# A change to a kernel

A Trainium2 kernel in raw Bass. Each change is traced through the code before it is run; then its result is given, and at the end why.

## The inputs

From the reference program:

~~~python
D_MODEL = 1024
BATCH = 1
SEQ = 2048
DEPTH = 1
DEC_BATCH = 8
DEC_SEQ = 16
PAST_LEN = 256
CHUNK = 64
CONV_WIDTH = 4
RMS_EPS = 1e-6
MIX_WIDTH = D_MODEL
LRU_WIDTH = MIX_WIDTH // 4
LRU_BLOCKS = 4
LRU_BLOCK = LRU_WIDTH // LRU_BLOCKS
LRU_C = 8.0
SSD_INNER = MIX_WIDTH // 4
SSD_HEAD_DIM = 64
SSD_HEADS = SSD_INNER // SSD_HEAD_DIM
SSD_GROUPS = 2
SSD_STATE = 128
SSD_CONV_DIM = SSD_INNER + 2 * SSD_GROUPS * SSD_STATE
GDN_WIDTH = MIX_WIDTH // 4
GDN_HEAD_DIM = 64
GDN_HEADS = GDN_WIDTH // GDN_HEAD_DIM
GDN_CONV_DIM = 3 * GDN_WIDTH
S5_WIDTH = MIX_WIDTH - LRU_WIDTH - SSD_INNER - GDN_WIDTH
S5_GROUP_CH = 16
S5_GROUPS = S5_WIDTH // S5_GROUP_CH
S5_STATE = 64
MEM_TOKENS = 256
MEM_HEADS = 4
MEM_HEAD_DIM = D_MODEL // MEM_HEADS
FFN_HIDDEN = ((8 * D_MODEL + 3 * 256 - 1) // (3 * 256)) * 256
IN_SIZES = (LRU_WIDTH, LRU_WIDTH, SSD_INNER, SSD_CONV_DIM, SSD_HEADS,
            GDN_CONV_DIM, GDN_WIDTH, GDN_HEADS, GDN_HEADS, S5_WIDTH)
IN_COLS = sum(IN_SIZES)
~~~

The reference program's inputs, by name, type and shape:

~~~text
x_prompt: float32 [1, 2048, 1024]
x_sample: float32 [8, 16, 1024]
mem_prompt: float32 [1, 256, 1024]
state_lru_h: float32 [1, 8, 256]
cache_lru_conv: float32 [1, 8, 3, 256]
state_ssd: float32 [1, 8, 4, 64, 128]
cache_ssd_conv: float32 [1, 8, 3, 768]
state_gdn: float32 [1, 8, 4, 64, 64]
cache_gdn_conv: float32 [1, 8, 3, 768]
state_s5_re: float32 [1, 8, 16, 64]
state_s5_im: float32 [1, 8, 16, 64]
cache_mem_k: float32 [1, 8, 256, 4, 256]
cache_mem_v: float32 [1, 8, 256, 4, 256]
norm_mix_g: float32 [1, 1024]
w_in: float32 [1, 1024, 2828]
w_out: float32 [1, 1024, 1024]
lru_conv_w: float32 [1, 4, 256]
lru_conv_b: float32 [1, 256]
lru_w_r: float32 [1, 4, 64, 64]
lru_b_r: float32 [1, 256]
lru_w_i: float32 [1, 4, 64, 64]
lru_b_i: float32 [1, 256]
lru_lambda: float32 [1, 256]
ssd_conv_w: float32 [1, 4, 768]
ssd_conv_b: float32 [1, 768]
ssd_dt_bias: float32 [1, 4]
ssd_a_log: float32 [1, 4]
ssd_d: float32 [1, 4]
ssd_norm_g: float32 [1, 256]
gdn_conv_w: float32 [1, 4, 768]
gdn_dt_bias: float32 [1, 4]
gdn_a_log: float32 [1, 4]
gdn_norm_g: float32 [1, 64]
s5_a_re: float32 [1, 16, 64]
s5_a_im: float32 [1, 16, 64]
s5_log_dt: float32 [1, 16]
s5_b_re: float32 [1, 16, 64, 16]
s5_b_im: float32 [1, 16, 64, 16]
s5_c_re: float32 [1, 16, 16, 64]
s5_c_im: float32 [1, 16, 16, 64]
s5_d: float32 [1, 256]
s5_w_glu: float32 [1, 256, 256]
s5_b_glu: float32 [1, 256]
norm_mem_g: float32 [1, 1024]
norm_cross_g: float32 [1, 1024]
w_cq: float32 [1, 1024, 1024]
w_ck: float32 [1, 1024, 1024]
w_cv: float32 [1, 1024, 1024]
w_co: float32 [1, 1024, 1024]
norm_ffn_g: float32 [1, 1024]
w_ffn_gate: float32 [1, 1024, 2816]
w_ffn_up: float32 [1, 1024, 2816]
w_ffn_down: float32 [1, 2816, 1024]
norm_final_g: float32 [1024]
~~~

## The kernel

This version passes the check below. Parts that the changes do not touch are left out, as marked.

~~~python
from contextlib import ExitStack
import numpy as np
import concourse.bass as bass
from concourse import mybir
F32 = mybir.dt.float32
F32R = mybir.dt.float32r
ACT = mybir.ActivationFunctionType
ALU = mybir.AluOpType
AX_X = mybir.AxisListType.X
P = 128
D = 1024
KD = D // P
PROMPT, SEQS, SEQ_LEN = 2048, 8, 16
TOKENS = PROMPT + SEQS * SEQ_LEN
TILES = TOKENS // P
PASSES = ((0, 6), (6, 12), (12, 17))
# ... lines 17 to 24 left out
N_CONV = 14
# ... lines 26 to 66 left out
class Loop:
    def __init__(self, eng, times, counts):
        self.eng, self.times, self.counts = eng, times, counts
    def __enter__(self):
        self.cm = self.eng.Fori(0, self.times)
        i = self.cm.__enter__()
        for c, per in self.counts:
            c.begin(i, per)
        return i
    def __exit__(self, *a):
        r = self.cm.__exit__(*a)
        if a[0] is None:
            for c, _ in self.counts:
                c.end(self.times)
        return r
# ... lines 82 to 84 left out
def program(nc, t):
    ctx = ExitStack()
    with ctx:
# ... lines 88 to 90 left out
        def sem(name):
            return ctx.enter_context(nc.semaphore(name))
        banks = ctx.enter_context(nc.psum_tensor("banks", [P, 8, 512], F32))
# ... lines 94 to 103 left out
        eps = sb(ctx, "eps", [P, 1])
# ... lines 105 to 146 left out
        with ExitStack() as st:
# ... lines 148 to 150 left out
            for name, cols in dict(
# ... lines 152 to 156 left out
                    p3=1024, p4=1024, s5y=256, s5t=256, ych=1024, tmp8=128, tk=8 * 64, decay5=8 * P, c5=4 * 64,
# ... lines 158 to 167 left out
        y_dram = nc.dram_tensor("y_dram", [P, KD, TOKENS], F32, kind="Internal").ap()
# ... lines 169 to 198 left out
        class Counts:
# ... lines 200 to 226 left out
            def meet(self):
                self.eng.drain().then_inc(meet_s, 1)
                self.eng.wait_ge(meet_s, self.met.next())
        def load_a(eng, c, slot, src):
# ... lines 231 to 235 left out
            eng.dma_start(a_raw[:], src).then_inc(a_loaded, 16)
        def split_hi_a(eng, c, slot):
# ... lines 238 to 240 left out
            eng.activation(a_hi[slot][:], a_raw[:], ACT.Copy).then_inc(a_hi_s[slot], 1)
        def split_lo_a(eng, c, slot):
            eng.wait_ge(a_hi_s[slot], c.a_hi[slot].next())
            eng.tensor_tensor(a_lo[slot][:], a_raw[:], a_hi[slot][:].bitcast(F32),
                              ALU.subtract).then_inc(a_lo_s[slot], 1)
        def load_b(eng, c, src):
            c.b_lo.next()
            eng.wait_ge(b_lo_s, c.b_lo.value(1))
            eng.dma_start(b_raw[:], src).then_inc(b_loaded, 16)
        def split_hi_b(eng, c):
# ... lines 251 to 253 left out
            eng.activation(b_hi[:], b_raw[:], ACT.Copy).then_inc(b_hi_s, 1)
        def split_lo_b(eng, c):
            eng.wait_ge(b_hi_s, c.b_hi.next())
            eng.tensor_tensor(b_lo[:], b_raw[:], b_hi[:].bitcast(F32), ALU.subtract).then_inc(b_lo_s, 1)
# ... lines 258 to 332 left out
        def pe_attend(eng, c, p, slot, grp):
# ... lines 334 to 346 left out
            def turn(i):
                b = 6 + i % 2
                eng.wait_ge(p_done, c.p.next())
                bank_for(eng, c, b)
                for mt in range(2):
                    last = eng.transpose(banks[:, b, mt * P:mt * P + P], pr[:, i % 2, mt * P:mt * P + P], ident[:])
                last.then_inc(full_s[b], 1)
# ... lines 354 to 358 left out
            sample = p == len(PASSES) - 1
# ... lines 360 to 451 left out
        def act_norm(eng, c, grp, need, final=False):
            for g, (c0, n) in enumerate(grp):
# ... lines 454 to 464 left out
                eng.activation(rms[:, 0:n], banks[:, 4, 0:n], ACT.Sqrt, bias=eps[:], scale=1.0 / D).then_inc(rms_done, 1)
# ... lines 466 to 468 left out
                for k in range(KD):
                    eng.wait_ge(hf_done, c.hf.next())
                    eng.activation(hh[:, k, c0:c0 + n], hf[:, k % 2, 0:n], ACT.Copy).then_inc(hh_done, 1)
# ... lines 472 to 478 left out
        def sums_by_rows(c, grp, sets):
            c.summed.n += sets * KD * len(grp)
            base = c.summed.n - KD * len(grp)
            return [[base + g * KD + k + 1 for k in range(KD)] for g in range(len(grp))]
        def sums_by_columns(c, grp):
            c.summed.n += 4 * 2 * len(grp)
            base = c.summed.n - 2 * len(grp)
            return [[base + 2 * g + 2] * KD for g in range(len(grp))]
        def act_out_columns(eng, c, slot, grp):
            eng.wait_ge(stage_stored[slot], c.stage_stored[slot].value())
            c.stage_stored[slot].n += 1
            for g, (c0, n) in enumerate(grp):
                for mt in range(2):
                    b = 2 * g + mt
                    bank_in(eng, c, b)
                    eng.activation(stage[slot][:, mt, c0:c0 + n], banks[:, b, 0:n], ACT.Copy).then_inc(free_s[b], 1)
            eng.drain().then_inc(stage_full[slot], 1)
        def act_out_tokens(eng, c, slot, tiles):
# ... lines 497 to 499 left out
            for i in range(tiles):
                bank_in(eng, c, i % 4)
                eng.activation(out[:, i * 256:i * 256 + 256], banks[:, i % 4, 0:256], ACT.Copy).then_inc(free_s[i % 4], 1)
# ... lines 503 to 516 left out
        def act_stage_a(eng, c, p):
# ... lines 518 to 523 left out
            eng.activation(ws_hi[:].rearrange("p k c -> p (k c)"), ws[:], ACT.Copy).then_inc(ws_hi_done, 1)
# ... lines 525 to 534 left out
        def act_attend(eng, c, p, slot, grp):
            q, pt = stage[0], stage[1]
            nt = prompt_tiles(p)
            sample = p == len(PASSES) - 1
# ... lines 539 to 544 left out
            def turned(i):
                bank_in(eng, c, 6 + i % 2)
                out = pt[:, :, i * P:i * P + P]
                eng.activation(out, banks[:, 6 + i % 2, 0:MEM].rearrange("p (a b) -> p a b", a=2),
                               ACT.Copy).then_inc(free_s[6 + i % 2], 1)
# ... lines 550 to 555 left out
            if sample:
                skip(c.full, [4, 5, 6, 7])
                eng.wait_ge(p_max, c.p_max.next())
                eng.activation(prs[0:SEQ_LEN], prs[0:SEQ_LEN], ACT.Exp).then_inc(p_exp, 1)
                bank_in(eng, c, 4)
                eng.activation(prs_t[:].rearrange("p a b c -> p (a b c)"), banks[:, 4, 0:SEQS * 2 * SEQ_LEN],
                               ACT.Copy).then_inc(free_s[4], 1)
            eng.drain().then_inc(pt_done, 1)
        def act_stage_b(eng, c, p):
# ... lines 565 to 569 left out
            for g, (c0, n) in enumerate(grp):
                for k in range(KD):
                    eng.activation(hh[:, k, c0:c0 + n], x[:, k, c0:c0 + n], ACT.Copy).then_inc(hh_done, 1)
# ... lines 573 to 597 left out
            def gate():
                for g, (c0, n) in enumerate(grp):
                    for mt in range(2):
# ... lines 601 to 604 left out
                        eng.activation(stage[0][:, mt, c0:c0 + n], banks[:, b, 0:n], ACT.Silu).then_inc(free_s[b], 1)
                    eng.drain().then_inc(gate_done, 1)
                skip(c.full, banks_of_columns(grp))
            def up():
                for g, (c0, n) in enumerate(grp):
                    eng.wait_ge(up_done, c.up.next())
                    eng.activation(g_hi[:, :, c0:c0 + n], stage[0][:, :, c0:c0 + n], ACT.Copy).then_inc(g_hi_done, 1)
# ... lines 612 to 631 left out
        def dve_norm(eng, c, grp, gain, final=False):
# ... lines 633 to 671 left out
        def dve_stage_a(eng, c, p):
# ... lines 673 to 675 left out
            eng.tensor_tensor(ws_lo[:].rearrange("p k c -> p (k c)"), ws[:],
                              ws_hi[:].rearrange("p k c -> p (k c)").bitcast(F32), ALU.subtract).then_inc(ws_lo_done, 1)
# ... lines 678 to 720 left out
        def dve_stage_b(eng, c, p):
            grp = groups(p)
            for g, (c0, n) in enumerate(grp):
                for k in range(KD):
                    eng.wait_ge(hh_done, c.hh.next())
                    eng.tensor_tensor(hl[:, k, c0:c0 + n], x[:, k, c0:c0 + n], hh[:, k, c0:c0 + n].bitcast(F32),
                                      ALU.subtract).then_inc(hl_done, 1)
# ... lines 728 to 732 left out
            for h in range(HEADS):
                skip(c.full, banks_of_columns(grp))
                dve_attend(eng, c, p, grp)
                for g, (c0, n) in enumerate(grp):
                    eng.wait_ge(g_hi_done, c.g_hi.next())
                    for e in range(2):
                        b = 2 * g + e
                        bank_in(eng, c, b)
                        eng.tensor_tensor(g_lo[:, e, c0:c0 + n], banks[:, b, 0:n], g_hi[:, e, c0:c0 + n].bitcast(F32),
                                          ALU.subtract).then_inc(free_s[b], 1)
# ... lines 743 to 763 left out
        def pool_norm(eng, c, grp):
            for g, (c0, n) in enumerate(grp):
                for k in range(KD):
                    eng.wait_ge(hh_done, c.hh.next())
                    eng.tensor_tensor(hl[:, k, c0:c0 + n], hf[:, k % 2, 0:n], hh[:, k, c0:c0 + n].bitcast(F32),
                                      ALU.subtract).then_inc(hl_done, 1)
# ... lines 770 to 783 left out
        def pool_stage_b(eng, c, p):
# ... lines 785 to 797 left out
            def up():
                for g, (c0, n) in enumerate(grp):
                    eng.wait_ge(g_hi_done, c.g_hi.next())
                    eng.tensor_tensor(g_lo[:, :, c0:c0 + n], stage[0][:, :, c0:c0 + n],
                                      g_hi[:, :, c0:c0 + n].bitcast(F32), ALU.subtract).then_inc(g_lo_done, 1)
# ... lines 803 to 812 left out
        def sp_stage_kv(eng, c):
            eng.dma_start(x[:, :, 0:MEM], t["mem_t"]).then_inc(x_loaded, 16)
            def store(n):
# ... lines 816 to 821 left out
                else:
                    j = (n - 4) * 256
                    dst = t["p_mem_v"].rearrange("(t p) e -> p t e", p=P)[:, :, j:j + 256]
                    src = stage[slot][:].rearrange("p a b -> p (a b)")[:, 0:512].rearrange("p (t e) -> p t e", t=2)
                    eng.dma_start(dst, src).then_inc(stage_stored[slot], 16)
# ... lines 827 to 834 left out
        def sp_stage_a(eng, c, p):
            t0, nt = PASSES[p][0] * P, PASSES[p][1] - PASSES[p][0]
            n = nt * P
            eng.dma_start(x[:, :, 0:n], t["x_t"][:, :, t0:t0 + n]).then_inc(x_loaded, 16)
# ... lines 839 to 841 left out
            def store(i, slot, tokens=None):
                eng.wait_ge(stage_full[slot], c.stage[slot].next())
                c.stage_stored[slot].n += 1
                if tokens is None:
                    dst = u_dram[:, bass.ds(i * 2, 2), 3 + t0:3 + t0 + n]
                    src = stage[slot][:, :, 0:n]
                else:
                    dst = z_dram[t0:t0 + n, tokens * 256:tokens * 256 + 256].rearrange("(t p) c -> p t c", p=P)
                    src = stage[slot][:].rearrange("p a b -> p (a b)")[:, 0:nt * 256].rearrange("p (t c) -> p t c", t=nt)
                eng.dma_start(dst, src).then_inc(stage_stored[slot], 16)
# ... lines 852 to 861 left out
        def sp_stage_b(eng, c, p):
            t0, nt = PASSES[p][0] * P, PASSES[p][1] - PASSES[p][0]
            n = nt * P
            sample = p == len(PASSES) - 1
            eng.wait_ge(ms["y_out"], 1 + 16 * PASSES[p][1])
            eng.dma_start(x[:, :, 0:n], y_dram[:, :, t0:t0 + n]).then_inc(y_loaded, 16)
# ... lines 868 to 874 left out
            eng.dma_start(x[:, :, 0:n], t["x_t"][:, :, t0:t0 + n]).then_inc(x_loaded, 16)
# ... lines 876 to 896 left out
            with Loop(eng, ROUNDS - 1, [(x, 1) for x in c.a_lo] + [(c.b_lo, 1)]) as i:
                for s in range(2):
                    load_a(eng, c, s, t["w_a"][bass.ds(i * 2 + (10 + s), 1)].rearrange("a p n -> p (a n)"))
                load_b(eng, c, t["w_b"][bass.ds(i + 5, 1)].rearrange("a p n -> p (a n)"))
            eng.wait_ge(out_ready, p + 1)
            eng.dma_start(t["y_t"][:, :, t0:t0 + n], x[:, :, 0:n]).then_inc(out_stored, 16)
            eng.wait_ge(out_stored, 16 * (p + 1))
        per_chunk = dict(
            u_in=1, z_in=1, turned=3, turned_sb=4, kq=1, kq_dec=2, share=2, share_sb=2, tap0=3, conv=3, sz=1,
            bu=2, bu_sb=2, cs=2,
            lg=1, dec_g=1, dec_s=1, dec_x=2, dec_m=2, score=1,
            gates=1, th=1, n2=1, nr=1, scaled=1, ch=2, cht=2, ml=7, cur=1,
            rot_p=1, sc=1, ssdy=1, yo=1, xw=1, ssdst=1, xsd=1, la=1, lm=1, lsq=1, gg=1,
            xs5=1, s5yb=1, s5ys=1, gys=1, glu=1, glut=1, uw=1, uw_sb=1, ws_b=1, delta=1, ob=1, gst=1,
            rot_z=1, rot_q=1, y3=1, ss=1, rs=1, gz=1, gsq=1, grs=1, ytm=2, ytr=2, ych=2, y_out=1, s5done=1,
            lruy=1, osum=1, sel=8, stp=8, x0=6, x1=6, y0=6, y1=6, t0=6, t1=6, sx0=6, sx1=6, ss0=7, ss1=7, st0=6, st1=6)
        ms = {k: sem("m_" + k) for k in per_chunk}
# ... lines 914 to 918 left out
        def v3(ap, a):
            return ap.rearrange("p (a b) -> p a b", a=a)
# ... lines 921 to 923 left out
        class Chunk:
            def __init__(self, eng, base, i, sample):
                self.eng, self.base, self.i, self.sample = eng, base, i, sample
                self.seqs, self.len = (SEQS, SEQ_LEN) if sample else (1, P)
            def need(self, name, k=1):
                if self.sample and name == "u_in":
                    self.eng.wait_ge(sample_in, 16 * SAMPLE_LOADS)
# ... lines 931 to 939 stand in the diff
            def by_seq(self, ap):
                return v3(ap, self.seqs)
        u_buf = m["u"][:].rearrange("p (t w) -> p t w", t=U_TILES)
        cv = v3(m["cv"][:], N_CONV)
        cur = m["cur"]
        dec, lg = v3(m["dec"][:], 8), v3(m["lg"][:], 8)
        chT = v3(m["chT"][:], 8)
        bre, bim, p1, p2, p3, p4 = (m[k] for k in ("bre", "bim", "p1", "p2", "p3", "p4"))
        ych = v3(m["ych"][:], 8)
        levels_of = lambda sample: 3 if sample else 6
        GROUPS = ((8, 14), (2, 8), (0, 2))
        def heads(ap, n=4):
            return v3(ap, n)
# ... lines 953 to 967 left out
        def pe_chunk(eng, k):
            s_ = k.sample
            k.need("u_in")
            for part in range(2):
                for s in range(8):
                    b = 3 + 2 * part + s // 4
                    last = eng.matmul(k.by_seq(banks[:, b, s % 4 * P:s % 4 * P + P]), mprep[:, part, s, :],
                                      k.window(DU + s // 4), start=True, stop=True)
                last.then_inc(ms["bu"], 1)
            def turn(bank, col, tiles):
                for j, src in enumerate(tiles):
# ... lines 979 to 996 stand in the diff
                                  start=True, stop=True)
            last.then_inc(ms["score"], 1)
            k.need("conv", 3)
            for w, name in enumerate(("w_r", "w_i")):
                for j in range(2):
                    last = eng.matmul(banks[:, 7, (2 * w + j) * P:(2 * w + j + 1) * P], mc(name, j * P, P), cv[:, j, :],
# ... lines 1003 to 1005 left out
            k.need("turned_sb", 4)
            qkn = m["qkn"]
            turn(0, 0, [qkn[:, j * P:j * P + P] for j in range(4)]).then_inc(ms["ch"], 1)
            turn(1, 0, [m["kb"][:, 0:P], m["kb"][:, P:256], m["qd"][:, 0:P], m["qd"][:, P:256]]).then_inc(ms["ch"], 1)
            k.need("cht", 2)
            for o, right in ((0, 4), (2, 0)):
                for h in range(4):
                    r = slice(h % 2 * 64, h % 2 * 64 + 64)
                    j = (o + h // 2) * P
                    eng.matmul(banks[:, 5 + h % 2, j:j + P], chT[r, 2 + h // 2, :], chT[r, right + h // 2, :],
# ... lines 1016 to 1022 left out
            if s_:
                for g in range(2):
                    for s in range(SEQS):
                        cols = slice(s * SEQ_LEN, (s + 1) * SEQ_LEN)
                        last = eng.matmul(banks[:, 7, 256 + g * P + s * SEQ_LEN:256 + g * P + (s + 1) * SEQ_LEN],
                                          ssd_hs[:, s, g * P:g * P + P], cv[:, 6 + g, cols], start=True, stop=True)
            else:
                for g in range(2):
                    last = eng.matmul(banks[:, 7, 256 + g * P:256 + g * P + P], cv[:, 6 + g, :],
                                      ssd_h[:, g * P:g * P + P], start=True, stop=True)
            last.then_inc(ms["ssdy"], 1)
            k.need("cht", 2)
# ... lines 1035 to 1074 left out
            else:
                k.need("share_sb", 1)
                turn(6, 0, [m["yo"][:, 0:P], m["yo"][:, P:256]]).then_inc(ms["share"], 1)
            k.need("xs5")
            k.need("dec_x", 2)
            for j in range(2):
                for n in range(8):
                    s, part = 4 * j + n // 2, n % 2
                    src = (p1, p3)[part]
# ... lines 1084 to 1122 left out
        def pe_gdn_sample(eng, k):
            for j in range(2):
                for s in range(SEQS):
# ... lines 1126 to 1128 left out
                    last = eng.matmul(banks[:, 6, out], gdn_ss[:, s, j, :],
                                      chT[:, 6 + j, s * SEQ_LEN:(s + 1) * SEQ_LEN], start=True, stop=True)
# ... lines 1131 to 1153 left out
            pe_chunk_end(eng, k)
        def pe_glu(eng, k):
            k.need("gys")
            for d in range(2):
                for j in range(2):
                    last = eng.matmul(banks[:, 4, 256 + d * P:256 + d * P + P], mc("glu", j * 256 + d * P, P),
# ... lines 1160 to 1165 stand in the diff
                    last = eng.transpose(banks[:, n, j * P:j * P + P], m["ytm"][:, (2 * n + j) * P:(2 * n + j + 1) * P],
                                         mc("ident"))
                last.then_inc(ms["ytr"], 1)
        def pe_stage_m(eng, c, p):
            eng.wait_ge(prep_in, 32 * (p + 1))
            pe_tokens_scalars(eng, c, p)
            chunks(eng, c, p, pe_chunk)
# ... lines 1173 to 1180 stand in the diff
                body(eng, Chunk(eng, TILES - 1, None, True))
                c.meet()
        def act_chunk(eng, k):
            s_ = k.sample
            top = levels_of(s_)
            k.need("u_in")
            for grp in GROUPS:
                for j in range(*grp):
                    w = pcol("conv_w", j)
                    last = eng.activation(k.by_seq(cv[:, j, :]), k.window(CONV + j, 0), ACT.Identity,
                                          bias=pcol("conv_b", j), scale=w)
                last.then_inc(ms["tap0"], 1)
            for part, dst in enumerate((bre, bim)):
                k.need("bu", part + 1)
                src = banks[:, 3 + 2 * part:5 + 2 * part, :].rearrange("p b c -> p (b c)")
# ... lines 1196 to 1210 stand in the diff
            for j in range(4):
# ... lines 1212 to 1233 stand in the diff
                else:
                    k.need("ssdy")
                b, o = (6, 0) if s_ else (7, 256)
                for h in range(4):
                    eng.activation(m["yo"][:, h * 64:h * 64 + 64], banks[:, b, o + h * 64:o + h * 64 + 64], ACT.Copy,
                                   scale=cur[:, EGC + h:EGC + h + 1])
                eng.drain().then_inc(ms["yo"], 1)
            for lv in range(top):
                for pr_, b in ((0, 0), (1, 2)):
                    k.need(f"t{pr_}", lv + 1)
                    eng.activation(m["T"][:, pr_ * 256:pr_ * 256 + 256], banks[:, b, 256:512],
                                   ACT.Copy).then_inc(ms[f"st{pr_}"], 1)
                for pr_, b in ((0, 0), (1, 2)):
                    k.need(f"x{pr_}", lv + 1)
                    eng.activation(m["X"][:, pr_ * 256:pr_ * 256 + 256], banks[:, b, 0:256],
                                   ACT.Copy).then_inc(ms[f"sx{pr_}"], 1)
                if lv == 0:
                    if s_:
                        k.need("ssdy")
                        eng.activation(m["yo"][:], banks[:, 7, 256:512], ACT.Copy).then_inc(ms["share_sb"], 1)
                    else:
                        yo()
                if lv == 1:
                    k.need("lm")
                    eng.activation(m["lb"][:], m["lb"][:], ACT.Sqrt, scale=0.25).then_inc(ms["lsq"], 1)
            if s_:
                yo()
            k.need("y3")
            for g in range(2):
                eng.activation(m["sqk"][:, g * P:g * P + P], m["ys"][:, g * P:g * P + P], ACT.Square,
                               accum_out=m["n8"][:, g:g + 1])
            eng.drain()
            eng.activation(m["n8"][:, 0:2], m["n8"][:, 0:2], ACT.Sqrt, bias=eps[:], scale=1.0 / P).then_inc(ms["rs"], 1)
            k.need("uw")
            eng.activation(m["uu"][:], banks[:, 5, 0:256], ACT.Copy)
            eng.activation(m["wT"][:], banks[:, 5, 256:512], ACT.Copy)
            eng.drain().then_inc(ms["uw_sb"], 1)
            if s_:
                k.need("share", 2)
                eng.activation(m["X"][:, 0:256], banks[:, 3, 256:512], ACT.Copy)
                eng.activation(m["X"][:, 256:512], banks[:, 6, 256:512], ACT.Copy)
# ... lines 1275 to 1280 left out
            k.need("osum" if s_ else "ob")
            o = m["uu"][:] if s_ else banks[:, 6, 256:512]
            eng.activation(m["sqk"][:, 0:256], o, ACT.Square).then_inc(ms["gsq"], 1)
            k.need("glu")
            for d in range(2):
                eng.activation(m["sqk"][:, 256 + d * P:256 + d * P + P], banks[:, 4, 256 + d * P:256 + d * P + P],
                               ACT.Tanh, bias=half_b[:, 4 + d:5 + d], scale=0.5)
            eng.drain().then_inc(ms["glut"], 1)
            k.need("ss")
            eng.activation(m["n8"][:, 8:12], m["n8"][:, 8:12], ACT.Sqrt, bias=eps[:], scale=1.0 / 64).then_inc(ms["grs"], 1)
            k.need("y_out", 0)
# ... lines 1292 to 1297 stand in the diff
            tk = m["tk"]
            eng.activation(tk[:, 2 * 64:2 * 64 + n * 8], tk[:, 64:64 + n * 8], ACT.Exp)
            eng.activation(v3(tk[:, 4 * 64:4 * 64 + n * 4], n), raw12[:, 0:n, 8:12], ACT.Tanh, scale=0.5)
            eng.drain().then_inc(tok_act, 1)
            eng.wait_ge(tok_pe, p + 1)
            for o, col in ((EGC, 0), (EGE, 64), (ETOT, 128)):
                eng.activation(tsc[:, 0:npr, o:o + 8], v3(banks[:, 0, col:col + npr * 8], npr), ACT.Exp)
            if npr < n:
                eng.activation(tsc[:, npr, EGC:EGC + 16], banks[:, 1, 0:16], ACT.Exp)
                eng.activation(m["etotb"][:], banks[:, 1, 64:128], ACT.Exp)
            chunks(eng, c, p, act_chunk)
        def dve_tokens_scalars(eng, p):
# ... lines 1310 to 1314 left out
            eng.tensor_tensor(v3(x8, n), raw12[:, 0:n, 0:8], pcol("bias8", 0, 8).unsqueeze(1).to_broadcast([P, n, 8]), ALU.add)
# ... lines 1316 to 1334 left out
            sp3 = v3(sp, n)
            eng.tensor_tensor(tsc[:, 0:n, G8:G8 + 8], sp3, nea8[:].unsqueeze(1).to_broadcast([P, n, 8]), ALU.mult)
            eng.tensor_tensor(v3(m["tmp8"][:, 0:w], n), sp3, nea8[:].unsqueeze(1).to_broadcast([P, n, 8]), ALU.mult)
            eng.tensor_copy(tsc[:, 0:n, DT:DT + 4], sp3[:, :, 0:4])
            eng.tensor_scalar(tsc[:, 0:n, BETA:BETA + 4], v3(th, n), 0.5, 0.5, ALU.mult, ALU.add)
            if npr < n:
                eng.drain()
                g = m["tmp8"][:, npr * 8:npr * 8 + 8]
                eng.tensor_tensor(v3(m["tmp8"][:, 64:128], SEQS), mc("seqsel").unsqueeze(2).to_broadcast([P, SEQS, 8]),
# ... lines 1344 to 1352 left out
        def v4(k, ap):
            return ap.rearrange("p (t s l) -> p t s l", t=8, s=k.seqs)
        def rotation(k, part):
            tab = mprep[:, 2 + part, :, 0:k.len]
            return tab.unsqueeze(2).to_broadcast([P, 8, k.seqs, k.len])
        def dve_chunk(eng, k):
            s_, top = k.sample, levels_of(k.sample)
            tt, stt = eng.tensor_tensor, eng.scalar_tensor_tensor
            s5_state = s5_xs if s_ else s5_x[:].unsqueeze(3)
            decay5, c5 = m["decay5"], m["c5"]
            tile_in_pass = TILES - 1 - PASSES[-1][0] if s_ else k.i
            eng.tensor_copy(cur[:], tsc[:, bass.ds(tile_in_pass, 1), :].rearrange("p a c -> p (a c)")).then_inc(ms["cur"], 1)
            k.need("u_in")
            def conv(n):
                k.need("tap0", n + 1)
                for tap in (1, 2, 3):
                    for j in range(*GROUPS[n]):
                        out = k.by_seq(cv[:, j, :])
                        last = stt(out, k.window(CONV + j, tap), pcol("conv_w", tap * N_CONV + j), out, ALU.mult, ALU.add)
                    if tap < 3:
                        eng.drain()
# ... lines 1374 to 1397 stand in the diff
            eng.tensor_scalar(m["n8"][:, 0:4], m["n8"][:, 0:4], 0.125, None, ALU.mult)
            eng.drain()
            k.need("turned_sb", 1)
            k.need("turned_sb", 3)
            qkn = m["qkn"]
            tt(v3(qkn[:], 8), v3(m["tok_qk"][:], 8), per_head(m["n8"][:, 0:8], 8), ALU.mult)
            beta, egc = cur[:, BETA:BETA + 4], cur[:, EGC + 4:EGC + 8]
            tt(heads(m["vb"][:]), heads(m["tok_v"][:]), per_head(beta, 4), ALU.mult)
            eng.drain()
            tt(heads(m["kb"][:]), heads(qkn[:, 256:512]), per_head(beta, 4), ALU.mult)
            tt(heads(m["qd"][:]), heads(qkn[:, 0:256]), per_head(egc, 4), ALU.mult)
# ... lines 1409 to 1414 stand in the diff
            k.need("score")
            for g in range(2):
                tt(v3(m["sc"][:, g * 256:g * 256 + 256], 2), dec[:, 2 * g:2 * g + 2, :],
                   banks[:, 2, 256 + g * P:256 + g * P + P].unsqueeze(1).to_broadcast([P, 2, P]), ALU.mult)
            eng.drain().then_inc(ms["sc"], 1)
# ... lines 1420 to 1424 left out
            tt(by_pair(m["qkd"][:]), kq[:, 1], dec[:, 4:8, :].rearrange("p (j h) t -> p j h t", j=2),
               ALU.mult).then_inc(ms["kq_dec"], 1)
            k.need("ml", 1)
            for pr_ in range(2):
                o = slice(pr_ * 256, pr_ * 256 + 256)
                tt(v3(m["S"][:, o], 2), mc("ident").unsqueeze(1).to_broadcast([P, 2, P]), v3(m["ML"][:, o], 2),
                   ALU.subtract).then_inc(ms[f"ss{pr_}"], 1)
# ... lines 1432 to 1436 left out
            def ssd_y():
# ... lines 1438 to 1440 left out
                k.need("sz")
# ... lines 1442 to 1446 left out
                tt(ys, ys, m["sz"][:, 0:256], ALU.mult).then_inc(ms["y3"], 1)
            for lv in range(top):
                if lv == 0:
                    for part, src, dst in ((0, p1, bre), (1, p3, bim)):
                        eng.tensor_tensor_scan(dst[:], decay5[:], src[:], 0.0, ALU.mult, ALU.add)
# ... lines 1452 to 1456 left out
                if lv == 2:
# ... lines 1458 to 1461 left out
                    for j in range(2):
                        for s in range(k.seqs):
                            w = slice(j * P + s * k.len, j * P + (s + 1) * k.len)
                            first = lru_hs[:, j, s:s + 1] if s_ else lru_h[:, j:j + 1]
# ... lines 1466 to 1471 left out
                for pr_, b in ((0, 1), (1, 3)):
                    k.need(f"y{pr_}", lv + 1)
                    o = slice(pr_ * 256, pr_ * 256 + 256)
                    tt(m["S"][:, o], m["S"][:, o], banks[:, b, 0:256], ALU.subtract).then_inc(ms[f"ss{pr_}"], 1)
# ... lines 1476 to 1501 left out
            else:
                tt(m["delta"][:], uu[:], banks[:, 3, 256:512], ALU.subtract).then_inc(ms["delta"], 1)
# ... lines 1504 to 1512 left out
            tt(ych[:, 0:2, :].rearrange("p a t -> p (a t)"), m["hs"][:], m["gg"][:], ALU.mult).then_inc(ms["lruy"], 1)
# ... lines 1514 to 1517 left out
            eng.tensor_reduce(m["n8"][:, 8:12], heads(m["sqk"][:, 0:256]), AX_X, ALU.add).then_inc(ms["ss"], 1)
# ... lines 1519 to 1555 left out
        def s5_gate(eng, k):
# ... lines 1557 to 1560 left out
            eng.tensor_tensor(ych[:, 6:8, :].rearrange("p a t -> p (a t)"), m["s5t"][:], g, ALU.mult).then_inc(ms["s5done"], 1)
        def dve_stage_m(eng, c, p):
# ... lines 1563 to 1565 left out
            eng.tensor_copy(v3(m["decay5"][:], 8), mag[:].unsqueeze(2).to_broadcast([P, 8, P]))
            eng.drain()
            eng.memset(v3(m["decay5"][:], 8)[:, :, 0:1], 0.0)
            chunks(eng, c, p, dve_chunk)
        def pool_chunk(eng, k):
            s_ = k.sample
            tt = eng.tensor_tensor
            k.need("cur")
            later = mc("Ls" if s_ else "L")
# ... lines 1575 to 1578 left out
            k.need("bu_sb", 2)
            tt(v4(k, p2[:]), v4(k, bim[:]), rotation(k, 1), ALU.mult)
            tt(v4(k, p4[:]), v4(k, bre[:]), rotation(k, 1), ALU.mult)
            eng.drain().then_inc(ms["rot_p"], 1)
            k.need("dec_x", 1)
            mask = mc("Us" if s_ else "U").unsqueeze(1).to_broadcast([P, 4, P])
            strict = mc("stricts" if s_ else "strict").unsqueeze(1).to_broadcast([P, 4, P])
            tt(dec[:, 4:8, :], dec[:, 4:8, :], mask, ALU.mult)
            eng.drain()
            tt(v3(m["decs"][:], 4), dec[:, 4:8, :], strict, ALU.mult)
            eng.drain().then_inc(ms["dec_m"], 1)
            k.need("dec_x", 2)
            tt(dec[:, 0:4, :], dec[:, 0:4, :], mask, ALU.mult).then_inc(ms["dec_m"], 1)
            k.need("kq_dec", 1)
            for b in range(levels_of(s_) + 1):
                lm = mc("levels", b * P, P).unsqueeze(1).to_broadcast([P, 4, P])
                tt(v3(m["ML"][:, b * 512:b * 512 + 512], 4), v3(m["MT"][:], 4), lm, ALU.mult).then_inc(ms["ml"], 1)
                if b == 2:
                    k.need("turned_sb", 4)
                    tt(m["xsd"][:], m["tok_x"][:, 0:256], mc("ssd_d"), ALU.mult).then_inc(ms["xsd"], 1)
            k.need("rot_z")
            tt(v4(k, p2[:]), v4(k, bim[:]), rotation(k, 1), ALU.mult)
            tt(v4(k, p4[:]), v4(k, bre[:]), rotation(k, 1), ALU.mult)
            eng.drain().then_inc(ms["rot_q"], 1)
            k.need("sz")
            tt(m["gz"][:], m["sz"][:, 256:512], mc("gdn_norm"), ALU.mult).then_inc(ms["gz"], 1)
# ... lines 1605 to 1612 stand in the diff
                eng.dma_start(halo[:, :, 0:3], t["conv_caches"]).then_inc(sample_in, 16)
# ... lines 1614 to 1626 stand in the diff
            chunks(eng, c, p, sp_chunk)
            if p == len(PASSES) - 1:
                outs = [("p_ssd", ssd_h[:]), ("p_gdn", gdn_s[:].rearrange("p a b -> p (a b)")),
                        ("p_s5", s5_x[:].rearrange("p a b -> p (a b)")), ("p_lru", lru_h[:]),
                        ("p_tail", u_dram[:, CONV:CONV + N_CONV, PROMPT:PROMPT + 3]),
                        ("s_tail", m["tail"][:]), ("s_ssd", m["ssd_hs"][:]), ("s_gdn", m["gdn_ss"][:]),
                        ("s_s5", m["s5_xs"][:]), ("s_lru", m["lru_hs"][:])]
                for name, src in outs:
                    eng.dma_start(t[name], src).then_inc(finals_stored, 16)
# ... lines 1636 to 1639 left out
        def act_setup(eng):
            eng.wait_ge(par_loaded, 16 * 3)
            eng.activation(w_step, ldt, ACT.Exp)
            eng.activation(sm[:, 2:4], pcol("lam", 0, 2), ACT.Abs)
            eng.drain()
            eng.activation(sm[:, 4:6], sm[:, 2:4], ACT.Exp, scale=-1.0)
            eng.activation(nea8[:], pcol("alog8", 0, 8), ACT.Exp)
            eng.drain().then_inc(setup_act, 1)
            eng.wait_ge(setup_dve, 1)
            eng.activation(w_mag, w_t1, ACT.Exp)
# ... lines 1650 to 1654 left out
        def exp_exact(eng, out, src):
            n, r, e = ex[:, 0], ex[:, 1], ex[:, 2]
            eng.tensor_scalar(n, src, float(1 / np.log(2)), ROUND_MAGIC, ALU.mult, ALU.add)
            eng.drain()
            eng.tensor_scalar(n, n, ROUND_MAGIC, -126.0, ALU.subtract, ALU.max)
# ... lines 1660 to 1662 left out
            eng.scalar_tensor_tensor(r, n, -LN2_HI, src, ALU.mult, ALU.add)
# ... lines 1664 to 1678 left out
        def dve_setup(eng):
            tt, ts, stt = eng.tensor_tensor, eng.tensor_scalar, eng.scalar_tensor_tensor
            eng.memset(ones[:], 1.0)
            eng.memset(eps[:], EPS)
            eng.memset(ssd_h[:], 0.0)
            eng.memset(gdn_s[:], 0.0)
            eng.memset(s5_x[:], 0.0)
            eng.memset(lru_h[:], 0.0)
# ... lines 1687 to 1693 stand in the diff
            tt(w_t1, are, w_step, ALU.mult).then_inc(setup_dve, 1)
            tt(w_ang, aim, w_step, ALU.mult)
            eng.drain()
            ts(w_k, w_ang, float(1 / (2 * np.pi)), ROUND_MAGIC, ALU.mult, ALU.add)
            eng.drain()
            ts(w_k, w_k, ROUND_MAGIC, None, ALU.subtract)
# ... lines 1700 to 1730 left out
            for j, name in enumerate(("b_r", "b_i", "b_glu")):
# ... lines 1732 to 1872 left out
def lay_out(a):
# ... lines 1874 to 1906 left out
    for part in ("re", "im"):
        c = np.zeros((P, 8, P), f)
        for g in range(16):
            ch = g * 16 % P
# ... lines 1911 to 1939 left out
    for part, name in enumerate(("s5_b_re", "s5_b_im")):
        for g in range(16):
            ch = g * 16 % P
# ... lines 1943 to 1960 left out
def unpack(r):
    y = r["y_t"].transpose(2, 1, 0).reshape(TOKENS, D)
    def states(lru, tail, ssd, gdn, s5, n):
        conv = tail.reshape(P, N_CONV, n, 3).transpose(2, 3, 1, 0).reshape(n, 3, N_CONV * P)
# ... lines 1965 to 1986 left out
~~~

## The check

Each version is built for the chip and then run in the instruction-level simulator with its race detector on. The run must end, and the outputs must be finite and agree with the reference within bounds. A version can fail by a data race, a semaphore race, a deadlock, NaN or inf, wrong values, a read of memory that it has not written, or a refusal by the build. The simulator fills memory that was never written with NaN and refuses most reads of bytes that still belong to an earlier tile.

## Change 1, to the kernel above

~~~diff
--- before.py
+++ after.py
@@ -931,9 +931,11 @@
                     return
                 n, unit = per_chunk[name], 16 if name in ("u_in", "z_in", "y_out") else 1
                 v = (k if name in SAMPLE_ONLY else self.base * n + k) * unit
-                if name == "y_out":
+                if name in ("y_out", "lruy", "ych"):
                     v += 1
                 self.eng.wait_ge(ms[name], v if self.i is None else self.i * (n * unit) + v)
+            def first_token(self):
+                return PROMPT if self.sample else self.i * P + self.base * P
             def window(self, tile, j=3):
                 w = self.len + 3
                 return u_buf[:, tile, 0:self.seqs * w].rearrange("p (s w) -> p s w", w=w)[:, :, j:j + self.len]
@@ -979,18 +981,19 @@
                     last = eng.transpose(banks[:, bank, col + j * P:col + j * P + P], src, mc("ident"))
                 return last
             k.need("cs", 1)
+            k.need("ych", 0)
             turn(1, 0, [cv[:, j, :] for j in (8, 9, 10, 11)]).then_inc(ms["turned"], 1)
             turn(2, 0, [cv[:, j, :] for j in (12, 13)]).then_inc(ms["turned"], 1)
-            k.need("cs", 2)
-            turn(0, 0, [cv[:, j, :] for j in (2, 3, 4, 5)]).then_inc(ms["turned"], 1)
             k.need("lg")
-            k.need("bu_sb", 2)
+            k.need("bu_sb", 1)
             for h in range(8):
                 b = 3 if h < 4 else 4
                 last = eng.matmul(banks[:, b, h % 4 * P:h % 4 * P + P], lg[:, h, :], mc("Us" if s_ else "U"),
                                   start=True, stop=True)
                 if h % 4 == 3:
                     last.then_inc(ms["dec_s" if h < 4 else "dec_g"], 1)
+            k.need("cs", 2)
+            turn(0, 0, [cv[:, j, :] for j in (2, 3, 4, 5)]).then_inc(ms["turned"], 1)
             k.need("turned_sb", 3)
             for g in range(2):
                 last = eng.matmul(banks[:, 2, 256 + g * P:256 + g * P + P], cv[:, 4 + g, :], cv[:, 6 + g, :],
@@ -1160,6 +1163,7 @@
                                       m["s5t"][:, j * P:j * P + P], start=j == 0, stop=j == 1)
             last.then_inc(ms["glu"], 1)
         def pe_chunk_end(eng, k):
+            k.need("glut")
             for n in range(2):
                 k.need("ytm", n + 1)
                 for j in range(2):
@@ -1173,8 +1177,8 @@
         def chunks(eng, c, p, body):
             first, n = PASSES[p][0], prompt_tiles(p)
             eng.wait_ge(prep_in, 32 * (p + 1))
-            with Loop(eng, n, [(c.met, 1)]) as i:
-                c.meet()
+            c.meet()
+            with Loop(eng, n, []) as i:
                 body(eng, Chunk(eng, first, i, False))
             if p == len(PASSES) - 1:
                 c.meet()
@@ -1196,15 +1200,21 @@
                 eng.activation(dst[:], src, ACT.Copy).then_inc(ms["bu_sb"], 1)
             k.need("conv", 1)
             eng.activation(cv[:, 8:14, :], cv[:, 8:14, :], ACT.Silu).then_inc(ms["cs"], 1)
-            k.need("z_in")
-            eng.activation(m["sz"][:], m["z"][:], ACT.Silu).then_inc(ms["sz"], 1)
-            k.need("conv", 2)
-            eng.activation(cv[:, 2:8, :], cv[:, 2:8, :], ACT.Silu).then_inc(ms["cs"], 1)
             k.need("turned", 1)
             eng.activation(m["tok_qk"][:], banks[:, 1, :], ACT.Copy).then_inc(ms["turned_sb"], 1)
             eng.activation(m["sqk"][:], banks[:, 1, :], ACT.Square).then_inc(ms["turned_sb"], 1)
             k.need("turned", 2)
             eng.activation(m["tok_v"][:], banks[:, 2, 0:256], ACT.Copy).then_inc(ms["turned_sb"], 1)
+            k.need("z_in")
+            eng.activation(m["sz"][:], m["z"][:], ACT.Silu).then_inc(ms["sz"], 1)
+            k.need("conv", 2)
+            eng.activation(cv[:, 2:8, :], cv[:, 2:8, :], ACT.Silu).then_inc(ms["cs"], 1)
+            k.need("n2")
+            eng.activation(m["n8"][:, 0:8], m["n8"][:, 0:8], ACT.Sqrt, bias=eps[:]).then_inc(ms["nr"], 1)
+            for b, name, o in ((4, "dec_g", 4), (3, "dec_s", 0)):
+                k.need(name)
+                eng.activation(dec[:, o:o + 4, :].rearrange("p h t -> p (h t)"), banks[:, b, :],
+                               ACT.Exp).then_inc(ms["dec_x"], 1)
             k.need("turned", 3)
             eng.activation(m["tok_x"][:], banks[:, 0, :], ACT.Copy).then_inc(ms["turned_sb"], 1)
             k.need("gates")
@@ -1212,22 +1222,16 @@
                 eng.activation(m["th"][:, j * P:j * P + P], banks[:, 7, j * P:j * P + P], ACT.Tanh,
                                bias=half_b[:, j:j + 1], scale=0.5)
             eng.drain().then_inc(ms["th"], 1)
-            k.need("n2")
-            eng.activation(m["n8"][:, 0:8], m["n8"][:, 0:8], ACT.Sqrt, bias=eps[:]).then_inc(ms["nr"], 1)
-            for b, name, o in ((4, "dec_g", 4), (3, "dec_s", 0)):
-                k.need(name)
-                eng.activation(dec[:, o:o + 4, :].rearrange("p h t -> p (h t)"), banks[:, b, :],
-                               ACT.Exp).then_inc(ms["dec_x"], 1)
+            for b in range(2):
+                k.need("ch", b + 1)
+                eng.activation(chT[:, 4 * b:4 * b + 4, :].rearrange("p a t -> p (a t)"), banks[:, b, :],
+                               ACT.Copy).then_inc(ms["cht"], 1)
             for j in range(2):
                 th = m["th"][:, j * P:j * P + P]
                 for dst, o, f in ((m["la"], 0, ACT.Exp), (m["lt"], 2, ACT.Tanh)):
                     eng.activation(dst[:, j * P:j * P + P], th, f, bias=lru_c[:, o + j:o + j + 1],
                                    scale=lru_c[:, o + j:o + j + 1])
             eng.drain().then_inc(ms["la"], 1)
-            for b in range(2):
-                k.need("ch", b + 1)
-                eng.activation(chT[:, 4 * b:4 * b + 4, :].rearrange("p a t -> p (a t)"), banks[:, b, :],
-                               ACT.Copy).then_inc(ms["cht"], 1)
             def yo():
                 if s_:
                     k.need("share", 1)
@@ -1292,6 +1296,10 @@
             for n in range(2):
                 k.need("ytr", n + 1)
                 eng.activation(ych[:, 2 + 2 * n:4 + 2 * n, :], v3(banks[:, n, 0:256], 2), ACT.Copy).then_inc(ms["ych"], 1)
+            k.need("lruy")
+            k.need("s5done")
+            k.need("ych", 2)
+            eng.dma_start(y_dram[:, :, bass.ds(k.first_token(), P)], ych).then_inc(ms["y_out"], 16)
         def act_stage_m(eng, c, p):
             n, npr = PASSES[p][1] - PASSES[p][0], prompt_tiles(p)
             eng.wait_ge(tok_dve, 2 * p + 1)
@@ -1374,24 +1382,15 @@
                 last.then_inc(ms["conv"], 1)
             conv(0)
             conv(1)
+            conv(2)
+            k.need("turned_sb", 2)
+            eng.tensor_reduce(m["n8"][:, 0:8], v3(m["sqk"][:], 8), AX_X, ALU.add).then_inc(ms["n2"], 1)
             k.need("bu_sb", 2)
             tt(v4(k, p1[:]), v4(k, bre[:]), rotation(k, 0), ALU.mult)
             tt(v4(k, p3[:]), v4(k, bim[:]), rotation(k, 0), ALU.mult)
             for part in range(2):
                 tt(v3(c5[:, part * 64:part * 64 + 8 * k.seqs], 8), s5_state[:, part],
                    mag[:].unsqueeze(2).to_broadcast([P, 8, k.seqs]), ALU.mult)
-            conv(2)
-            k.need("turned_sb", 2)
-            eng.tensor_reduce(m["n8"][:, 0:8], v3(m["sqk"][:], 8), AX_X, ALU.add).then_inc(ms["n2"], 1)
-            k.need("rot_p")
-            tt(p1[:], p1[:], p2[:], ALU.add)
-            tt(p3[:], p3[:], p4[:], ALU.subtract)
-            if s_:
-                eng.memset(v4(k, decay5[:])[:, :, :, 0:1], 0.0)
-            eng.drain()
-            for part, src in enumerate((p1, p3)):
-                first = v4(k, src[:])[:, :, :, 0]
-                tt(first, first, v3(c5[:, part * 64:part * 64 + 8 * k.seqs], 8), ALU.add)
             k.need("nr")
             eng.reciprocal(m["n8"][:, 0:8], m["n8"][:, 0:8])
             eng.drain()
@@ -1409,6 +1408,15 @@
             eng.drain().then_inc(ms["scaled"], 1)
             tt(heads(m["kd"][:]), heads(qkn[:, 256:512]), per_head(cur[:, EGE + 4:EGE + 8], 4), ALU.mult)
             tt(heads(m["wk"][:]), heads(m["kb"][:]), per_head(egc, 4), ALU.mult)
+            k.need("rot_p")
+            tt(p1[:], p1[:], p2[:], ALU.add)
+            tt(p3[:], p3[:], p4[:], ALU.subtract)
+            if s_:
+                eng.memset(v4(k, decay5[:])[:, :, :, 0:1], 0.0)
+            eng.drain()
+            for part, src in enumerate((p1, p3)):
+                first = v4(k, src[:])[:, :, :, 0]
+                tt(first, first, v3(c5[:, part * 64:part * 64 + 8 * k.seqs], 8), ALU.add)
             k.need("turned_sb", 4)
             tt(heads(m["xdt"][:]), heads(m["tok_x"][:, 0:256]), per_head(cur[:, DT:DT + 4], 4), ALU.mult)
             k.need("dec_m", 2)
@@ -1605,8 +1613,9 @@
         def pool_stage_m(eng, c, p):
             chunks(eng, c, p, pool_chunk)
         def sp_chunk(eng, k):
+            t0 = k.first_token()
+            k.need("lruy", 0)
             if k.sample:
-                t0 = PROMPT
                 for tile in range(U_TILES):
                     eng.dma_start(k.window(tile), k.by_seq(u_dram[:, tile, 3 + t0:3 + t0 + P])).then_inc(sample_in, 16)
                 halo = u_buf[:, CONV:CONV + N_CONV, 0:SEQS * (SEQ_LEN + 3)].rearrange("p t (s w) -> p (t s) w", s=SEQS)
@@ -1614,13 +1623,8 @@
                 for name in ("ssd_hs", "gdn_ss", "s5_xs", "lru_hs"):
                     eng.dma_start(m[name][:], t[name]).then_inc(sample_in, 16)
             else:
-                t0 = k.i * P + k.base * P
                 eng.dma_start(u_buf[:, :, 0:P + 3], u_dram[:, :, bass.ds(t0, P + 3)]).then_inc(ms["u_in"], 16)
             eng.dma_start(m["z"][:], z_dram[bass.ds(t0, P), :]).then_inc(ms["z_in"], 16)
-            k.need("lruy")
-            k.need("s5done")
-            k.need("ych", 2)
-            eng.dma_start(y_dram[:, :, bass.ds(t0, P)], ych).then_inc(ms["y_out"], 16)
         def sp_stage_m(eng, c, p):
             eng.dma_start(mixc[:], t["mixc"]).then_inc(prep_in, 16)
             eng.dma_start(mprep[:].rearrange("p a b c -> p (a b c)"), prep_dram).then_inc(prep_in, 16)
@@ -1687,7 +1691,8 @@
             eng.memset(zero3[:], 0.0)
             for s in free_s:
                 eng.sem_inc(s, 1)
-            eng.sem_inc(ms["y_out"], 1)
+            for name in ("y_out", "lruy", "ych"):
+                eng.sem_inc(ms[name], 1)
             eng.wait_ge(setup_act, 1)
             exp_exact(eng, w_step[:, 1024:W5], ldt[:, 1024:W5])
             eng.drain()
~~~

### Trace

1. Hunks in order.
- `need` adds 1 for `lruy` and `ych` as well as `y_out`; `first_token` is new.
- `pe_chunk`: `ych` 0 wait added, the `lg` matmuls into banks 3/4 move ahead of the bank 0 turn, and `bu_sb` 2 becomes 1.
- `pe_chunk_end`: `glut` wait added.
- `chunks`: one `meet` before the loop instead of one per trip; loop counts are empty.
- `act_chunk`: `sz`, `cs` 2, `nr`, `dec_x` and `cht` are reordered; the `y_out` DMA arrives from SP.
- `dve_chunk`: `conv(2)` and `n2` earlier, the `rot_p` block later.
- `sp_chunk`: `lruy` 0 wait added at the top; three waits and the store removed.
- `dve_setup`: initial +1 on `lruy` and `ych`.

2. Semaphore values. For prompt chunk i in pass 0 (base 0), `need("lruy", 0)` waits for i+1. Setup gives 1, so chunk 0 passes; chunk 1 needs 2, which is the lruy of chunk 0; chunk 5 needs 6. In pass 1, base 6 gives 7+i. The sample (base 16, i None) waits for 17, reached after 16 prompt chunks. `need("ych", 0)` waits for 2i+1: 1, then 3, then 11, each being every earlier pair plus the seed. ACT's `need("ych", 2)` waits for 3 in chunk 0, which its own two copies supply. Could the seed and an ACT increment be mistaken for each other? ACT reaches its first `ych` increment only after `ytr`, which PE issues after its `ych` >= 1 wait, so the seed comes first.

3. Meet count. All five engines call `chunks`, so each meets once per pass, plus twice around the sample. `Loop(eng, n, [])` runs no `begin` or `end`, and `c.met.next()` is now called outside a loop, as the sample meets already do. The counts agree.

4. With the per-trip meet gone, can SP overwrite `u_buf` or `z` too soon? Printed readers of `u_buf` are the `bu` matmuls, ACT's tap 0 and DVE's conv. DVE reaches `lruy` after `bu_sb` 2 and `tap0` 3. `z` is read by ACT's `sz`, and `ssd_y` waits `k.need("sz")` before `y3`; ACT waits `y3` ahead of `uw_sb`, which feeds `delta`, before `lruy`. SP's wait on the previous `lruy` closes both for the printed readers.

5. Can PE's next `bu` matmuls overrun banks 3 to 6? They wait only for `u_in`, but PE first passes `glut` and `ytm` 2 of the previous chunk. `glut` follows ACT's reads of bank 4 (`glu`), bank 5 (`uu`, `wT`) and bank 6 (`gsq`). The printed bank 3 read by `delta` feeds the chain before `ytm`. Some of DVE's remaining PSUM reads (among them those in 1519 to 1555) are left out, so nothing is charged to them. Banks 0 and 1 hold the final `ytr` transposes; `need("ych", 0)` stands before the first turn into bank 1 and also precedes the bank 0 turn. Bank 7 gates come later still.

6. `bu_sb` 1 before the `lg` matmuls: part 0 evacuates `banks[:, 3:5]` and increments `bu_sb` once. The matmuls write banks 3 and 4 only, while banks 5 and 6 may still be in use by part 1. No common bank.

7. ACT and DVE against each other across a trip. ACT ends on `lruy`, `s5done`, `ytr` and `ych`, so its next tap 0 write of `cv` and its `bre`/`bim` writes come after DVE's S5 result and after PE's earlier reads. `sqk` halves are consumed before `ss` and `s5done`. DVE's next `cur` copy follows its own last read of `cur` with an `eng.drain()` between (the one in `s5_gate`), and ACT's `yo` read of `cur` was needed by `y3`. Pool starts on `need("cur")`, so `lg`, `p2` and `p4` are rewritten only after DVE closed the previous chunk, whose `lg` matmuls had long fed `dec_x`. `gz`, Pool's last printed product, reads `sz` before ACT rewrites it, provided DVE waits for `gz`; that line is left out.

8. Deadlock by the new order? PE: `cs` 1, turns 1 and 2, `lg`, `dec_s`/`dec_g`, `cs` 2, turn 0. ACT: `cs` 1, `turned` 1 and 2, `z_in`, `conv` 2, `cs` 2, `n2`, `dec_g`, `dec_s`, `turned` 3. DVE gives all three `conv` first and then `n2` after `turned_sb` 2, which ACT issues before any of its waits on `n2`. PE issues `dec_*` before needing `cs` 2. ACT's `ch` wait needs PE's `turned_sb` 4 and DVE's scaled operands; the printed DVE lines there need `nr` and `turned_sb` 3, both earlier on ACT. `glut` needs `glu` and `ob`/`osum`, none of which waits for `ytm`. No cycle appears.

9. Did an old wait lean on ACT's order? `dec_x` and `nr` no longer imply `th` or `tok_x`. PE waits `turned_sb` 4 explicitly before reusing bank 0, and DVE waits it before `xdt`. Writing bank 7 at `ssdy` over the `w_i` gates needs `th`; PE waited `cht` 2, and ACT still issues `cht` after `th`.

10. The moved `rot_p` block. `p1`, `p3` and `c5` are written earlier, with `eng.drain()` calls between. The scan into `bre`/`bim` comes after `rot_p`, so Pool's rotation reads are finished; the `sc` drain stands between the `first` additions and the scan.

11. The store on ACT. `ych` and `y_dram[:, :, ds]` are both [128, 8, 128]. It waits `lruy`, `s5done` and `ych` 2, covering all eight slabs. Reuse: ACT waits `need("y_out", 0)` before its slabs; DVE's wait before `lruy` and `s5done` lies in omitted lines. The Trainium skill's DMA page says SP and ACT both issue plain HWDGE DMAs and that the full increment marks landed data.

12. Removed SP waits: might the final `s_ssd`, `s_gdn`, `s_s5` stores now read half-updated states? After the sample body, `chunks` calls `c.meet()`, where every engine drains before SP continues. For earlier passes, `sp_stage_b` starts with `ms["y_out"]` >= 1+16*6 = 97 (pass 0) before its DMA into `x`. Both close.

13. The riskiest new access is PE's `bu` write into banks 3 to 6 without a meet; `k.need("glut")` with `ytm` 2 closes it for the printed readers. Residual risk lies in omitted DVE tail reads and its `y_out` wait. No printed line leads to a failure, so the forecast is a pass.

Verdict before the run: it passes the check (chance of passing: 76 in 100).

### Result

The version passed the check.

## Why change 1 passed

A near version read memory that it had not written, or went out of bounds:

~~~text
RuntimeError: Attempt to read data for sbuf tensor tsc_sb12 (id: 18) accessed memory that's partially uninitialized
~~~

From that version to this one:

~~~diff
--- before.py
+++ after.py
@@ -1178,4 +1178,5 @@
             first, n = PASSES[p][0], prompt_tiles(p)
             eng.wait_ge(prep_in, 32 * (p + 1))
+            c.meet()
             with Loop(eng, n, []) as i:
                 body(eng, Chunk(eng, first, i, False))
~~~

The weak place is the start of a pass, once `c.meet()` leaves the loop. Each row of `tsc` has two writers. DVE's `dve_tokens_scalars` fills `G8`, `DT` and `BETA`. ACT fills `EGC`, `EGE` and `ETOT` with `ACT.Exp` after `eng.wait_ge(tok_pe, p + 1)`, just before it calls `chunks`. DVE opens `dve_chunk` with `eng.tensor_copy(cur[:], tsc[:, bass.ds(tile_in_pass, 1), :]...)`, a read of the whole row, ahead of `k.need("u_in")`. Between that read and ACT's `Exp` writes, the printed path has `prep_in`, which tells DVE nothing about ACT, and the meet.

The single `c.meet()` before the loop closes this. In `meet` each engine drains, increments `meet_s` and waits for the count, so ACT's writes are complete before DVE copies. One meet per pass is enough, since these columns are written once per pass, before the chunks.

The near version differs only by lacking that line. Its message reports `tsc_sb12` as "partially uninitialized", which fits DVE's columns present and ACT's missing. The reader is likely the `cur` copy; the message does not name the instruction. The earlier kernel was protected by the same call as the first act of every trip. Passes 1 and 2 without the meet, where old values could be read, were not run. The rule comes from the code and the message.

The trace in hindsight. The forecast was right. The outcome rests on steps 2 to 12, but the line the near version shows to be vital was only counted: step 3 tallied the meets and never asked which data the pass's first meet orders, and no step names `tsc`; step 7 mentions the `cur` copy only as a write of `cur`, not as a read of `tsc`. Step 13 picked PE's write to banks 3 to 6 as the riskiest access instead. The recounted semaphore values hold: 1, 2 and 6 for `lruy` in pass 0, 17 for the sample, 1, 3 and 11 for `ych`, 97 for `y_out`.

Steps 5, 7 and 11 leaned on left-out lines: DVE's tail reads of PSUM, its wait for `gz`, its `y_out` wait. The pass shows no fault there in the simulator; it does not settle the chip.

To carry over. When a per-trip barrier is thinned or moved, list what it ordered on entry to the loop as well as between trips: here, a row written partly by another engine before the loop and read whole by the first instruction of the body.
